# A change to a kernel

A Trainium2 kernel in raw Bass. Each change is traced through the code before it is run; then its result is given, and at the end why.

## The inputs

From the reference program:

~~~python
D_MODEL = 1024
BATCH = 1
SEQ = 512
DEPTH = 2
GRID_W = 64
CTX_LEN = 256
N_MIXERS = 4
EPS = 1e-6
NEG_INF = -1e30
CHUNK = 64
HG_HEADS = 8
HG_DK = 128
HG_DV = D_MODEL // HG_HEADS
HG_IN = 3 * HG_HEADS * HG_DK + HG_HEADS * HG_DV + D_MODEL
SSM_D_INNER = 2 * D_MODEL
SSM_HEADDIM = 64
SSM_HEADS = SSM_D_INNER // SSM_HEADDIM
SSM_GROUPS = 4
SSM_STATE = 128
SSM_CONV = 5
SSM_CONV_DIM = SSM_D_INNER + 2 * SSM_GROUPS * SSM_STATE
SSM_IN_DIM = SSM_D_INNER + SSM_CONV_DIM + 2 * SSM_HEADS
POOL_WINDOWS = (2, 4, 8, 16)
POOL_GROUP = D_MODEL // len(POOL_WINDOWS)
ATT_HEAD_DIM = 64
ATT_Q_HEADS = D_MODEL // ATT_HEAD_DIM
ATT_KV_HEADS = 4
ATT_WINDOW = 128
ATT_BLOCK = 128
ROPE_THETA = 10000.0
FFN_HIDDEN = -(-8 * D_MODEL // (3 * 256)) * 256
N_OCC = tuple((DEPTH - m + N_MIXERS - 1) // N_MIXERS for m in range(N_MIXERS))
kernel_name = "hybrid_interleaved_dit_prefix_ctx"
~~~

The reference program's inputs, by name, type and shape:

~~~text
x: float32 [1, 512, 1024]
c: float32 [1, 1024]
ctx: float32 [1, 256, 1024]
c_ctx: float32 [1024]
ada_w: float32 [2, 1024, 6144]
ada_b: float32 [2, 6144]
norm_w: float32 [2, 2, 1024]
ffn_w_in: float32 [2, 1024, 5632]
ffn_w_out: float32 [2, 2816, 1024]
final_norm_w: float32 [1024]
hg_w_in: float32 [1, 1024, 5120]
hg_lb: float32 [2, 3, 1024]
hg_norm_w: float32 [1, 128]
hg_w_out: float32 [1, 1024, 1024]
ssm_w_in: float32 [1, 1024, 5184]
ssm_conv_w: float32 [1, 5, 3072]
ssm_conv_b: float32 [1, 3072]
ssm_dt_bias: float32 [1, 2, 32]
ssm_a_log: float32 [1, 2, 32]
ssm_d: float32 [1, 32]
ssm_norm_w: float32 [1, 2048]
ssm_w_out: float32 [1, 2048, 1024]
pool_w: float32 [0, 4, 256, 256]
pool_scale: float32 [0, 1024]
att_w_qkv: float32 [0, 1024, 1536]
att_sink: float32 [0, 16]
att_w_out: float32 [0, 1024, 1024]
~~~

## The kernel

This version passes the check below. Parts that the changes do not touch are left out, as marked.

~~~python
from contextlib import ExitStack
import concourse.bass as bass
from concourse import mybir
F32 = mybir.dt.float32
F32R = mybir.dt.float32r
BF16 = mybir.dt.bfloat16
I32 = mybir.dt.int32
ALU = mybir.AluOpType
ACT = mybir.ActivationFunctionType
P = 128
D = 1024
KT = D // P
NLAT, NCTX = 512, 256
T = NLAT + NCTX
NBLK = T // P
LBLK = NLAT // P
# ... lines 17 to 36 left out
HPG = 8
HP = 64
NH = GROUPS * HPG
# ... lines 40 to 44 left out
HK = 4 * HPG
HR = HK + 2 * (NLAT // P)
# ... lines 47 to 90 left out
def memory(nc):
# ... lines 92 to 105 left out
    R = run(base,
            ("ident", (P, P)), ("ones", (P, 1)), ("mhalf", (P, 8)), ("carry", (P, 1)), ("csil", (P, KT, 2)), ("pick", (P, STRIP)), ("csnow", (P, KT, STRIP)), ("nil", (P, STRIP)),
            ("colA", (P, 97)), ("colB", (P, 96)), ("colC", (P, 120)), ("mods", (P, 2, 48, 2)), ("afac", (P, 2, 2, KT, 2)),
            ("stat", (P, 8)), ("rstd", (P, 8)), ("lb", (P, 2, HEADS)), ("oml", (P, 2, HEADS)),
            ("segm", (P, T)), ("mask0", (P, 1, CH), I32), ("mask1", (P, 1, CH), I32),
            *[(f"raw{i}", (P, PK, P)) for i in (0, 1)],
# ... lines 112 to 121 left out
    for w in ("hi", "lo"):
        run(m_at["h" + w], (f"ada{w}", (P, KT, 512)))
# ... lines 124 to 147 left out
    run(R, *[(n, (2 * NH, NBLK)) for n in ("cl", "dtb", "aneg")], ("dt", (2 * NH, T)), ("cumS", (2 * NH, T)),
        *[(n, (P, NBLK, 2 * NH)) for n in ("wT", "ecT", "dec")],
        ("own", (P, NLAT)), ("owncb", (P, LBLK)), ("ownx", (P, LBLK, HPG)), ("dtT", (P, LBLK, NH)), ("dall", (P, NH)),
# ... lines 151 to 154 left out
        ("sc0", (P, GW)), ("sc1", (P, GW)), ("yb", (P, GT, NLAT)), ("ytm", (P, LBLK, GW)),
        ("cuts", (P, NLAT), F32R), ("shifts", (P, NLAT), F32R), ("hrow", (P, NLAT), F32R), ("hsel", (P, 2 * HPG, P), F32R))
    run(m_at["yb"], *[(n, (2 * NH, T)) for n in ("dzt", "dza", "dze", "dln", "dt2")])
    run(m_at["yb"], ("yblo", (P, GT, NLAT), F32R))
    run(m_at["yb"], ("xown", (P, LBLK, GW)))
# ... lines 160 to 164 left out
    run(m_at["hhi"], ("ofin", (P, LBLK, D)))
    run(m_at["hlo"], ("xw", (P, KT, NLAT)))
    return m
def program(nc, x, c, ctx_x, c_ctx, ada_w, ada_b, norm_w, ffn_w_in, ffn_w_out, final_norm_w, hg_w_in, hg_lb,
            hg_norm_w, hg_w_out, ssm_w_in, ssm_conv_w, ssm_conv_b, ssm_dt_bias, ssm_a_log, ssm_d, ssm_norm_w,
            ssm_w_out, out):
    with ExitStack() as ctx:
        m = memory(nc)
        G = ctx.enter_context(nc.psum_tensor("G", [P, 2, 1024], F32))
        S = ctx.enter_context(nc.psum_tensor("S", [P, 4, 512], F32))
        Gq = G[:, :, :].rearrange("p s (h n) -> p (s h) n", h=2)
        Sf = S[:, :, :].rearrange("p b n -> p (b n)")
# ... lines 177 to 181 left out
        names = """clear rows xin0 xin1 xin2 xin3 xin4 xin5 adain slab0 slab1 slab2 slab3 raw0 raw1 small parked0 back0 back0q summed hgm mrow mturn modev1 place stk stkc sraw0 sraw1 ssm shi slo spd sc sv sg smid smh sml tq thi tlo segs parked1 back1 yout yin0 yin1 yin2 outd
            ident cols tpe tdve ada arows modev afac csil lbs hi lo pan took0 took1
# ... lines 184 to 186 left out
            later owns owna halo dtv dts dtl cutp hin hcon pdt dtT negm xt eq xp tap conv ytr stc sm ec sl em mm yo yd xw ds stf stb ymc ym2
# ... lines 188 to 218 left out
        def block(ap, b):
            return ap[:, b * P:(b + 1) * P]
# ... lines 221 to 254 left out
        def product_end(pe, tl, ins, rows=None):
# ... lines 256 to 324 left out
        def slab_load(sp, l, col, before, to="adaw"):
# ... lines 326 to 343 left out
        def stack_of(n):
            return S[:, 1 - n, SLAB:2 * SLAB]
# ... lines 346 to 360 left out
        def stack_zeros(pe, n, start):
            for o in range(0, P, STRIP):
                for b in (0, 1):
                    ins = pe.matmul(block(stack_of(n), b)[o:o + STRIP, :], m["nil"][:, :],
# ... lines 365 to 371 left out
        def stack_turn(pe, n):
# ... lines 373 to 375 left out
            for b in (0, 1):
                ins = pe.matmul(S[:, 1, b * STRIP:(b + 1) * STRIP], block(m["mrow1"][:, :], b), m["pick"][:, :],
                                start=True, stop=True)
            ins.then_inc(s["mturn"], 1)
        def stack_mods(dve, n):
            t, slabs = 2 * STACKED * n, (STACKED, 24 - STACKED)[n]
            dve.wait_ge(s["mturn"], n + 1)
            for b in (0, 1):
                bias = m["colB"][:, 48 + t + b:48 + t + 2 * slabs:2].rearrange("p (t a) -> p t a", a=1)
                ins = dve.tensor_tensor(m["mods"][:, 1, t + b:t + 2 * slabs:2, :],
                                        S[:, 1, b * STRIP:b * STRIP + 2 * slabs].rearrange("p (t a) -> p t a", a=2),
# ... lines 387 to 409 left out
        def rows_turn(pe, tl):
            pe.wait_ge(s["summed"], SL_HGO)
            for b in (0, 1):
                ins = pe.matmul(turned_columns(tl.slot, b), block(m["rowsum"][:, :], b), m["pick"][:, :],
# ... lines 414 to 531 left out
        def sums_pe(pe, N, e, segs):
            pe.wait_ge(s["sqd"], SQ[N] + (SQ_IN[N] if e else KT))
            for b in half_blocks(segs, e):
                ins = pe.matmul(S[:, 0, b:b + 1], block(squares_of(N)[1], b), ones[:, :], start=True, stop=True)
            ins.then_inc(s["ssum"], 1)
        def mean_half(dve, N, e, segs):
            bs = half_blocks(segs, e)
            dve.wait_ge(s["ssum"], 2 * N + e - 1)
            mean_dve(dve, S[:, 0, bs.start:bs.stop], D, bs.start)
# ... lines 541 to 545 left out
        def factors_of(segs, e):
            t0, t1 = span(segs, e)
            return S[:, 2 + e, 0:t1 - t0]
        def spread_pe(pe, K, bs, to):
            pe.wait_ge(s["rstd"], K + 1)
            for i, b in enumerate(bs):
                ins = pe.matmul(block(to, i), m["rstd"][:, b:b + 1].to_broadcast([P, P]), ident[:, :],
# ... lines 553 to 607 left out
        def by_block(ap):
            return ap.rearrange("p (b n) -> p b n", n=P)
# ... lines 610 to 622 left out
        def hg_tensor_scan(pe, v, h, step):
            pair = PAIR[(step - 1) % 2]
            bank = 2 * ((step - 1) % 2)
            if step == 1:
                pe.wait_ge(s["og0"], 1 if isinstance(h, int) and h == 0 else h)
                pe.wait_ge(took[v.slot], v.turn + 1)
                for b in range(NBLK):
                    ins = pe.transpose(block(pair, b), block(m["vT"][:, :], b), ident[:, :])
            elif step in (2, 3):
# ... lines 632 to 637 left out
                for b in range(NBLK):
                    ins = pe.transpose(block(pair, b), block(kd[d][:, :], b), ident[:, :])
# ... lines 640 to 652 left out
            elif step in (5, 6, 7):
# ... lines 654 to 659 left out
                for d, cc, bk, pos in ds_place(step - 5, step - 5):
                    o = CH * (cc % 2)
                    ins = pe.matmul(S[:, bank + bk, pos * P:(pos + 1) * P], kdtm[d][o:o + CH, cc // 2, :],
                                    m["vtm"][o:o + CH, cc // 2, :], start=True, stop=True)
            ins.then_inc(s["step"], 1)
        def hg_tensor_turn(pe, h):
            pe.wait_ge(s["osn"], h + 1)
            for b in range(NBLK):
                ins = pe.transpose(block(PAIR[0], b), block(m["osb"][:, :], b), ident[:, :])
            ins.then_inc(s["turned"], 1)
        def hg_tensor_out(pe, h, n):
# ... lines 671 to 675 left out
            elif n == NBLK - LBLK:
                for own in ("sf", "sb"):
                    pe.wait_ge(s[own], 11 * h + 11)
            to = block(PAIR[1], b)
# ... lines 680 to 688 left out
        OUT_ORDER = list(range(LBLK, NBLK)) + list(range(LBLK))
# ... lines 690 to 803 left out
        def states(dve, h, step):
            bank = 2 * ((step - 1) % 2)
            for d, cc, bk, pos in ds_place(step - 5, step - 5):
                i = ORDER[d].index(cc)
                to, new = sin[d][:, ORDER[d][i + 1], :], S[:, bank + bk, pos * P:(pos + 1) * P]
# ... lines 809 to 815 left out
        def hg_vector(dve, pn, kinds, hn_, v, vlot, h, hl):
# ... lines 817 to 829 left out
            for j in range(5):
# ... lines 831 to 884 left out
                if j == 4 and h is not None:
                    dve.wait_ge(s["osq"], h + 1)
                    dve.tensor_reduce(m["osum"][:, 0:NBLK], by_block(osq[:, :]), axis=mybir.AxisListType.X,
# ... lines 888 to 894 left out
                if j == 4 and h is not None:
                    dve.wait_ge(s["rstd"], h + (RSTD_HEADS + 1))
                    r = m["rstd"][:, 0:NBLK].rearrange("p (b a) -> p b a", a=1)
                    dve.tensor_tensor(by_block(m["osb"][:, :]), by_block(PAIR[1][:, 0:T]),
# ... lines 899 to 1391 left out
                sp.wait_ge(s["pan"], PAN_F0 + 2 * j - 1)
                slab(j)
            for p in range(len(PARTS[0])):
                at = down_at(0, p)[0]
                if p:
                    before = down_at(0, p - 1)[0]
                    def one(U, j):
                        peeled = isinstance(j, int)
                        if U.slot:
                            sp.wait_ge(s["lo"], before.n + KT)
                        if U.past(1):
                            sp.wait_ge(s["slo"], U.n * 7 + (-6))
                        r = sraw[1 - U.slot]
                        blk = j + blocks_before(0, p)
                        for h, c in ((0, 0), (1, FFN)):
                            sp.dma_start(r[:, h, :, :], cols_of(w_in, blk * P + c)).then_inc(s[f"sraw{1 - U.slot}"], 16)
                        if peeled and j == 0:
                            return
                        if p < 3 or peeled:
                            n = slab_of(p, j + (-1))
                        else:
                            n = U.half + 16 if U.c % 2 else None
                        if n is not None:
                            sp.wait_ge(s["stk"], n + (1 - n0))
                            slab(n)
                        if peeled:
                            sp.wait_ge(s["stk"], slab_of(p, j) + 1 - n0)
                            slab(slab_of(p, j))
                    pairs_of(sp, p, one)
                def down(pn, j):
                    if p and isinstance(j, int) and j == 0:
                        sp.wait_ge(s["slo"], 7 * p * PAIRS)
                    down_sync(sp, 0, pn, j, p)
                downs_of(sp, at, down)
                for j in (KT - 2, KT - 1):
                    down(at + j, j)
        def ffn1_sync(sp):
            def gate_up(pn, tl, i, cnt, ahead, p):
                gate_up_sync(sp, 1, pn, i + blocks_before(1, p))
            def down(pn, tl, j, ahead, p):
                down_sync(sp, 1, pn, j, p)
            def last(pn, tl):
                for j in (KT - 2, KT - 1):
                    down_sync(sp, 1, pn + j, j, len(PARTS[1]) - 1)
            ffn1_loop(sp, gate_up, down, last)
        SLABS = (2, 0, 3, 1)
        ada, arow = (m["adahi"], m["adalo"], m["ada0"], m["ada1"]), (m["arow0"], m["arow1"])
        def slab_sync(sp, i):
            sp.dma_start(ada[i][:, :, :],
                         ada_w[0][:, SLABS[i] * 512:(SLABS[i] + 1) * 512].rearrange("(k p) n -> p k n", p=P))\
                .then_inc(s[f"slab{i}"], 16)
        def slab_strips(pe, i):
            pe.wait_ge(s[f"slab{i}"], 16)
            strips(pe, [(S[:, i % 2, :], ada[i])]).then_inc(s["ada"], 1)
        def slab_columns(i):
            return S[:, 2 + i if i < 2 else i % 2, 0:8]
        def slab_turned_of(pe, i):
            for b in range(4):
                ins = turned(pe, slab_columns(i)[:, 2 * b:2 * b + 2], block(arow[i % 2][:, :], b))
            ins.then_inc(s["ada"], 1)
        def slab_mods(dve, i):
            t = SLABS[i] * 4
            bias = m["colB"][:, t:t + 4].rearrange("p (t a) -> p t a", a=1)
            dve.tensor_tensor(m["mods"][:, 0, t:t + 4, :], slab_columns(i).rearrange("p (t a) -> p t a", a=2),
                              bias.to_broadcast([P, 4, 2]), ALU.add).then_inc(s["modev"], 1)
        def product_first(pe, pn):
            product_begin(pe, pn, pn)
            for u in range(2 * KT + LAG[0]):
                if u < 2 * KT:
                    e, k = norm_place(0, u)
                    pe.wait_ge(s["hlo"], u + 1)
                    ins = product_block(pe, pn, pn, m["hhi"], m["hlo"], k, KT, SEGS, half=e, apart=False)
                if u == 2 * KT - 1:
                    product_end(pe, pn, ins, rows=lambda: slab_rows(pe, pn, 0))
                if u == LAG[0]:
                    product_begin(pe, pn + 1, pn + 1)
                if u >= LAG[0]:
                    e, k = norm_place(0, u - LAG[0])
                    ins = product_block(pe, pn + 1, pn + 1, m["hhi"], m["hlo"], k, KT, SEGS, half=e, apart=False)
                if u == 2:
# ... lines 1472 to 1494 stand in the diff
        N_CONST = 11 + STRIPS
        LAT = SEGS[:1]
        N2 = 2
        xpad = (m["xpad0"], m["xpad1"])
        PANELS = [("x", i) for i in range(GT)] + [("b", 0), ("c", 0)] + [("z", i) for i in range(GT)]
        CONVS = PANELS[:GT + 2]
        CONV_TILES = (DI + 2 * GROUPS * P) // P
        def ss_cols(kind, i, g):
            start = {"z": i * P, "b": BC0, "c": CC0, "x": XBC0 + i * P}[kind]
            width = P if kind in "bc" else GW
            return (g + (-1)) * width + (start + width)
        def conv_tile(kind, i, g):
            return {"x": g * GT + i, "b": g + NH // 2, "c": g + (NH // 2 + GROUPS)}[kind]
        def conv_to(kind, i):
            return {"b": m["bfm"][:, :], "c": m["cfm"][:, :]}[kind] if kind in "bc" else m["xfm"][:, i, :]
        def per_head(t, b, d, g):
            return t[:, b, bass.ds(g * HPG + d * NH, HPG)].rearrange("p (h a) -> p h a", a=1)\
                .to_broadcast([P, HPG, HP])
        def hd(ap):
            return ap.rearrange("p (h c) -> p h c", c=HP)
        DT_ACT, DT_DVE, DT_TURN = (1, 5, 7, 8), (1, 2, 3, 4, 4, 6, 7, 7, 8), (8, 7)
        def dt_scalar(act):
            act.wait_ge(s["parked1"], 16)
            pn = At(PAN_DT)
            split_hi(act, pn + 2, KT)
            zt, za, e, ln = (m[n][:, :] for n in ("dzt", "dza", "dze", "dln"))
            act.activation(as_halves(zt, T), g_tokens(pn.slot, T, P - 2 * NH), ACT.Copy)\
                .then_inc(took[pn.slot], 1)
            act.wait_ge(s["small"], 64)
            act.activation(m["aneg"][:, 1:2], m["aneg"][:, 0:1], ACT.Exp).then_inc(s["dts"], 1)
            yield
            act.wait_ge(s["dtv"], 1)
            act.activation(e, za, ACT.Abs).then_inc(s["dts"], 1)
            act.wait_ge(s["dts"], 2)
            act.activation(zt, e, ACT.Exp, scale=-1.0).then_inc(s["dts"], 1)
            act.wait_ge(s["dts"], 3)
            act.activation(ln, zt, ACT.Ln, bias=1.0).then_inc(s["dts"], 1)
            yield
            act.wait_ge(s["dtv"], DT_LOG)
            act.activation(ln, ln, ACT.Ln).then_inc(s["dts"], 1)
            yield
            act.wait_ge(s["dtv"], DT_CUT)
            for b in range(NBLK):
                ins = act.activation(block(m["dzt"][:, :], b), block(m["cumS"][:, :], b), ACT.Exp, scale=-1.0,
                                     bias=m["cl"][:, b:b + 1])
            ins.then_inc(s["dts"], 1)
            act.activation(m["cuts"][0:2 * NH, :], m["cumS"][:, 0:NLAT], ACT.Copy).then_inc(s["dts"], 1)
            yield
            act.wait_ge(s["dtv"], DT_CUT + 1)
            act.activation(m["shifts"][0:2 * NH, :], m["dln"][:, 0:NLAT], ACT.Copy).then_inc(s["dts"], 1)
            act.wait_ge(s["pdt"], 1)
            act.activation(m["ecT"][:, :, :].rearrange("p b h -> p (b h)"), PAIR[0][:, 0:NBLK * 2 * NH], ACT.Exp)
            act.activation(m["dtT"][:, :, :], PAIR[0][:, NBLK * 2 * NH:(NBLK + LBLK) * 2 * NH]
                           .rearrange("p (b h) -> p b h", h=2 * NH)[:, :, NH:2 * NH], ACT.Copy)
            act.activation(m["wT"][:, :, :].rearrange("p b h -> p (b h)"), PAIR[1][:, 0:NBLK * 2 * NH], ACT.Copy)
            act.activation(m["dec"][:, :, :].rearrange("p b h -> p (b h)"),
                           PAIR[1][:, NBLK * 2 * NH:2 * NBLK * 2 * NH], ACT.Exp).then_inc(s["dtT"], 1)
            yield
        DT_LOG, DT_CUT = 11, 16
        def dt_vector(dve):
            n = [0]
            def link(ins):
                n[0] += 1
                ins.then_inc(s["dtv"], 1)
                dve.wait_ge(s["dtv"], n[0])
            pn = At(PAN_DT)
            dve.wait_ge(s["parked1"], 16)
            split_lo(dve, pn + 2, KT)
            zt, z, ln, t2, den, iz = (m[n_][:, :] for n_ in ("dzt", "dza", "dln", "dt2", "dt", "cumS"))
            dve.wait_ge(took[pn.slot], pn.turn + 1)
            dve.wait_ge(s["small"], 64)
            link(dve.tensor_scalar(z, zt, m["dtb"][:, 0:1], None, ALU.add))
            yield
            dve.wait_ge(s["dts"], 3)
            link(dve.tensor_scalar(den, zt, 1.0, -1.0, ALU.add, ALU.add))
            link(dve.tensor_scalar(iz, den, 0.0, None, ALU.is_equal))
            link(dve.tensor_tensor(den, den, iz, ALU.add))
            yield
            link(dve.reciprocal(t2, den))
            link(dve.tensor_tensor(t2, t2, zt, ALU.mult))
# ... lines 1575 to 1617 left out
        def dt_turn(pe):
            pe.wait_ge(s["dtd"], 1)
            H2 = 2 * NH
            for to, at, src, blocks in ((PAIR[0], 0, "cumS", NBLK), (PAIR[0], NBLK, "dt", LBLK), (PAIR[1], 0, "dzt", NBLK)):
# ... lines 1622 to 1633 left out
        def ss_scalar(act, dt, ss, g, q, prev):
# ... lines 1635 to 1642 left out
            def head_start(hh):
                act.wait_ge(s["sm"], HPG * q + hh + 1)
                if hh >= 2:
                    act.wait_ge(s["yd"], HPG * q + hh - 1)
                act.activation(m[f"e{hh % 2}"][:, :], S[:, 0, :], ACT.Copy).then_inc(s["ec"], 1)
            def head_decays(hh):
                act.wait_ge(s["sl"], HPG * q + hh + 1)
                e = m[f"e{hh % 2}"][:, :]
# ... lines 1651 to 1692 left out
                if q is not None and j == 7:
                    for i_ in range(GT):
                        act.wait_ge(s["yz"], GT * q + i_ + 1)
                        if i_ >= 2:
                            act.wait_ge(s["yr"], GT * q + i_ - 1)
                        act.activation(m[f"sc{i_ % 2}"][:, :], m["yb"][:, i_, :], ACT.Square).then_inc(s["ysq"], 1)
                if ss is not None:
                    for n in ((0, 1, 2) if j == 8 else (3, 4, 5) if j == 9 else ()) if q is not None else range(6 * (j == 9)):
                        turn_out(act, g, n)
                        if q is not None and j == 9:
                            for i_ in ROWS_AT[n]:
                                row_hi(act, q, i_, m["ybhi"])
                if ss is None and j == 8:
                    for i_ in range(GT):
                        row_hi(act, q, i_, m["y3hi"])
        ROWS_AT = {3: (0,), 4: (1, 2), 5: (3,)}
        def row_hi(act, q, i_, to):
            act.wait_ge(s["yn"], q * GT + (i_ + 1))
            act.activation(to[:, i_, :], m["yb"][:, i_, :], ACT.Copy).then_inc(s["yh"], 1)
        def row_lo(dve, q, i_, hi):
            dve.wait_ge(s["yh"], q * GT + (i_ + 1))
            dve.tensor_tensor(m["yblo"][:, i_, :], m["yb"][:, i_, :], f32(hi[:, i_, :]), ALU.subtract)\
                .then_inc(s["yl"], 1)
        def turn_out(act, g, n):
            act.wait_ge(s["ytr"], 6 * g + n + 1)
            if n == 0:
                ins = act.activation(m["btm"][:, :, :].rearrange("p b n -> p (b n)"), PAIR[0][:, 0:T], ACT.Copy)
            elif n == 1:
                ins = act.activation(m["cb"][:, :], S[:, 2, :], ACT.Copy)
            else:
                ins = act.activation(m["xtm"][:, :, (n - 2) * P:(n - 1) * P],
                                     PAIR[n % 2][:, 0:T].rearrange("p (b n) -> p b n", n=P), ACT.Copy)
            ins.then_inc(s["stc"], 1)
        def chain_values(dve, q, n):
            d, k, b = chain_at(n)
            if n == 0:
                dve.wait_ge(s["stc"], 6 * q + 6)
            if k < NBLK - 1:
                dve.tensor_tensor(hd(m[f"wx{d}"][:, :]), hd(m["xtm"][:, b, :]), per_head(m["wT"], b, d, q),
                                  ALU.mult).then_inc(s["xw"], 1)
        def chain_vector(dve, q, n):
            d, k, b = chain_at(n)
            st, own = m[f"st{d}"], states_of[d]
            if 0 < n < 2 * NBLK - 1:
                chain_values(dve, q, n + 1)
            if b < LBLK:
                dve.wait_ge(s["yo"], 2 * LBLK * q + 2 * (k - 2) + d + 1)
                if k == 2 and d == 0:
                    dve.wait_ge(s["yout"], q * 32 + 16)
                if k < 4:
                    dve.tensor_tensor(hd(m["ytm"][:, b, :]), hd(S[:, 2 + d, :]),
                                      per_head(m["ecT"], b, d, q), ALU.mult).then_inc(s["ymc"], 1)
                else:
                    dve.tensor_tensor(hd(m["sc0"][:, :]), hd(S[:, 2 + d, :]),
                                      per_head(m["ecT"], b, d, q), ALU.mult).then_inc(s["ymc"], 1)
            if 0 < k < NBLK - 1:
                dve.wait_ge(own, state(q, k))
                dve.tensor_tensor(hd(st[:, :]), hd(st[:, :]), per_head(m["dec"], b, d, q), ALU.mult)\
                    .then_inc(own, 1)
            if b < LBLK and k >= 4:
                y0 = 12 * q + 4 + 4 * (k - 4) + 2 * d
                dve.wait_ge(s["ymc"], y0 + 1)
                dve.tensor_tensor(m["ytm"][:, b, :], m["ytm"][:, b, :], m["sc0"][:, :], ALU.add)\
                    .then_inc(s["ymc"], 1)
                dve.wait_ge(s["ymc"], y0 + 2)
            if k < NBLK - 1:
                dve.wait_ge(s["ds"], 2 * (NBLK - 1) * q + 2 * k + d + 1)
                if k == 0:
                    dve.tensor_copy(st[:, :], S[:, d, :]).then_inc(own, 1)
                else:
                    dve.wait_ge(own, state(q, k) + 1)
                    dve.tensor_tensor(st[:, :], st[:, :], S[:, d, :], ALU.add).then_inc(own, 1)
        def chain_tensor(pe, q, n):
            d, k, b = chain_at(n)
            if k:
                pe.wait_ge(states_of[d], state(q, k))
            if b < LBLK:
                pe.matmul(S[:, 2 + d, :], block(m["cfm"][:, :], b), m[f"st{d}"][:, :],
                          start=True, stop=True).then_inc(s["yo"], 1)
            if k < NBLK - 1:
# ... lines 1773 to 1783 stand in the diff
            dve.tensor_tensor(e, e, m["cb"][:, :], ALU.mult).then_inc(s["mm"], 1)
        def head_out(dve, q, hh):
            if hh == 0:
# ... lines 1787 to 1793 stand in the diff
                before = (ss + j + (-1) if j else prev) if ss is not None else (prev if j == 0 else None)
                kind, i = PANELS[j - 1]
                ci = CONVS.index((kind, i)) if before is not None and kind != "z" else None
                def tap(k):
                    if ci is None:
                        return
                    if k == 1:
                        dve.wait_ge(s["xp"], 6 * g + ci + 1)
                    else:
                        dve.wait_ge(s["tap"], 24 * g + 4 * ci + k - 1)
                    n = NLAT if kind == "c" else T + 2
                    dve.scalar_tensor_tensor(m["acc"][:, 0:n], xpad[ci % 2][:, k:k + n],
                                             m["colC"][:, bass.ds(conv_tile(kind, i, g) + k * CONV_TILES, 1)],
                                             m["acc"][:, 0:n], ALU.mult, ALU.add).then_inc(s["tap"], 1)
                if ss is not None and q is not None and j == 9:
                    for i_ in range(GT - 1):
                        row_lo(dve, q, i_, m["ybhi"])
                    chain_values(dve, g, 0)
                if before is not None and ss is not None:
                    split_lo(dve, before + 2, KT)
                if ss is None and j == 1:
                    split_lo(dve, prev + 2, KT)
                if ss is None and j in SO_SPLITS and j < 7:
                    split_lo(dve, At(PAN_SO + SO_SPLITS[j]), KT)
                h0 = 2 * (j - 3)
                if q is not None and 3 <= j < 7:
                    if j > 3:
                        head_out(dve, q, h0 - 2)
                    head_select(dve, q, h0)
                    head_weights(dve, q, h0)
                    if j > 3:
                        head_out(dve, q, h0 - 1)
                for u in range(4):
                    if q is not None and j < 3:
                        chain_vector(dve, q, 4 * j + u)
                    if q is not None and 3 <= j < 7 and u == 3:
                        head_select(dve, q, h0 + 1)
                    tap(u + 1)
                if q is None:
                    for _ in range(DT_DVE.count(j)):
                        next(dt)
                if q is not None and 3 <= j < 7:
                    head_weights(dve, q, h0 + 1)
                if q is not None and j == 7:
                    if ss is None:
                        split_lo(dve, At(PAN_SO + SO_SPLITS[j]), KT)
                    head_out(dve, q, HPG - 2)
                    head_out(dve, q, HPG - 1)
                    for i_ in range(GT):
                        yb = m["yb"][:, i_, :]
                        dve.wait_ge(s["ytt"], GT * q + i_ + 1)
                        dve.tensor_tensor(yb, S[:, i_, :], m["z"][:, bass.ds(q % 2, 1), i_, :].rearrange("p a t -> p (a t)"),
                                          ALU.mult).then_inc(s["yz"], 1)
                    total = m["wx0"][:, :]
                    for i_ in range(1, GT):
                        dve.wait_ge(s["ysq"], GT * q + i_ + 1)
                        if i_ > 1:
                            dve.wait_ge(s["yr"], GT * q + i_)
                        dve.tensor_tensor(total, m["sc0"][:, :] if i_ == 1 else total, m[f"sc{i_ % 2}"][:, :], ALU.add)\
                            .then_inc(s["yr"], 2 if i_ == 1 else 1)
                if q is not None and j == 8:
                    dve.wait_ge(s["ysum"], q + 1)
                    mean_dve(dve, group_sums(ss)[:, 0:LBLK], GW)
                    if ss is None:
                        split_lo(dve, At(PAN_SO + SO_SPLITS[j]), KT)
                    dve.wait_ge(s["rbc"], q + (RBC_GROUPS + 1))
                    for i_ in range(GT):
                        yb = m["yb"][:, i_, :]
                        dve.scalar_tensor_tensor(yb, yb, m["colA"][:, bass.ds(q * GT + (COL_SN + i_), 1)],
                                                 group_factors(ss), ALU.mult, ALU.mult).then_inc(s["yn"], 1)
                if ss is not None and j == 9:
                    if q is None:
                        chain_values(dve, g, 0)
                    chain_values(dve, g, 1)
                if ss is not None and q is not None and j == 9:
                    row_lo(dve, q, GT - 1, m["ybhi"])
                if ss is None and j == 8:
                    for i_ in range(GT):
                        row_lo(dve, q, i_, m["y3hi"])
        def group_sums(ss):
            return S[:, 0, :] if ss is None else Gq[:, 1, :]
        def group_factors(ss):
            return S[:, 1, :] if ss is None else Gq[:, 3, :]
# ... lines 1877 to 1879 left out
        def ss_between(pe, ss, g, q, j, k):
            if q is not None:
                if j < 3 and k % 2 == 0:
                    chain_tensor(pe, q, 4 * j + k // 2)
                if 3 <= j < 7:
                    hh = 2 * (j - 3) + k // 4
                    if k % 4 == 1 + (hh == 0):
                        heads_seg(pe, q, hh)
                    elif k % 4 == 3 and hh:
                        heads_y(pe, q, hh - 1)
                if (j, k) == (7, 3):
                    heads_y(pe, q, HPG - 1)
                if (j, k) == (7, 5):
                    pe.wait_ge(s["ym2"], HPG * q + HPG)
                    for i_ in range(GT):
                        for b in range(LBLK):
                            ins = pe.transpose(block(S[:, i_, :], b), m["ytm"][:, b, i_ * P:(i_ + 1) * P], ident[:, :])
                        ins.then_inc(s["ytt"], 1)
                if (j, k) == ((8, 1) if ss is None else SUMS_BESIDE):
                    pe.wait_ge(s["yr"], GT * q + GT)
                    for b in range(LBLK):
                        ins = pe.matmul(group_sums(ss)[:, b:b + 1], block(m["wx0"][:, :], b), ones[:, :],
                                        start=True, stop=True)
                    ins.then_inc(s["ysum"], 1)
                if (j, k) == ((8, 4) if ss is None else SPREAD_BESIDE):
                    spread_pe(pe, q + RSTD_GROUPS, range(LBLK), group_factors(ss))
                if ss is not None and (j, k) == (9, KT - 1):
                    pe.wait_ge(s["yn"], q * GT + GT)
            elif (j, k) == DT_TURN:
                dt_turn(pe)
            turns = TURNS_FIRST if q is None else TURNS
            if g is not None and (j, k) in turns:
                n = turns[j, k]
                if n == 0:
                    pe.wait_ge(s["conv"], 6 * g + 6)
                    if q is None:
                        pe.wait_ge(s["dtT"], 1)
                    else:
                        pe.wait_ge(s["yz"], q * GT + GT)
                    for b in range(NBLK):
                        ins = pe.transpose(block(PAIR[0], b), block(m["bfm"][:, :], b), ident[:, :])
                elif n == 1:
                    for b in range(LBLK):
                        ins = pe.matmul(block(S[:, 2, :], b), block(m["bfm"][:, :], b), block(m["cfm"][:, :], b),
                                        start=True, stop=True)
                else:
                    pe.wait_ge(s["stc"], 6 * g + n - 1)
                    for b in range(NBLK):
                        ins = pe.transpose(block(PAIR[n % 2], b), block(m["xfm"][:, n - 2, :], b), ident[:, :])
                ins.then_inc(s["ytr"], 1)
        def ss_tensor(pe, beside, ss, g, q, prev):
            for j, (kind, i) in enumerate(PANELS):
                if q is None and j == 0:
                    continue
                if ss is not None:
                    product(pe, ss + j, ss + j, m["hhi"], m["hlo"], KT, LAT if kind in "zc" else SEGS,
                            between=lambda k: ss_between(pe, ss, g, q, j, k))
                else:
                    for k in range(KT):
                        ss_between(pe, None, None, q, j, k)
                        for _ in range(SO_BESIDE.get((j, k), 0)):
                            next(beside)
        def head_rows(pool, g):
            hs = slice(g * HPG, (g + 1) * HPG)
            for e in (0, 1):
                for d in (0, 1):
                    r = (2 * e + d) * HPG
                    pool.dma_start(m["hrow"][r:r + HPG, :], cut_park[e, d, hs, :]).then_inc(s["hin"], 16)
                    pool.dma_start(m["hsel"][HK + e * LBLK:HK + (e + 1) * LBLK, d * HPG:(d + 1) * HPG, :],
                                   shift_park[e, d, hs, :].rearrange("h (b t) -> b h t", t=P)).then_inc(s["hin"], 16)
        def own_tokens(pool, q):
            def step(n, ins):
                ins.then_inc(s["owns"], 1)
                pool.wait_ge(s["owns"], 11 * q + n)
            def heads(ap):
                return ap.rearrange("p (b a) -> p b a", a=1).to_broadcast([P, LBLK, HPG])
            pool.wait_ge(s["stc"], 6 * q + 2)
            step(1, pool.tensor_tensor(by_block(m["own"][:, :]), by_block(m["cb"][:, :]),
                                       ident[:, :].rearrange("p (a t) -> p a t", a=1).to_broadcast([P, LBLK, P]), ALU.mult))
            half = P // 2
            for n in range(7):
                own = by_block(m["own"][:, :])
                to = m["owncb"][:, :].rearrange("p (b a) -> p b a", a=1) if half == 1 else own[:, :, 0:half]
                step(2 + n, pool.tensor_tensor(to, own[:, :, 0:half], own[:, :, half:2 * half], ALU.add))
                half //= 2
            step(9, pool.tensor_tensor(m["ownx"][:, :, :], m["dtT"][:, :, q * HPG:(q + 1) * HPG], heads(m["owncb"][:, :]),
                                       ALU.mult))
            step(10, pool.tensor_tensor(m["ownx"][:, :, :], m["ownx"][:, :, :],
                                       m["dall"][:, q * HPG:(q + 1) * HPG].rearrange("p (a h) -> p a h", a=1)
                                       .to_broadcast([P, LBLK, HPG]), ALU.add))
            pool.wait_ge(s["stc"], 6 * q + 6)
            pool.wait_ge(s["yout"], q * 32 + 16)
            step(11, pool.tensor_tensor(m["xown"][:, :, :].rearrange("p b (h c) -> p (b h) c", c=HP),
                                       m["xtm"][:, 0:LBLK, :].rearrange("p b (h c) -> p (b h) c", c=HP),
                                       m["ownx"][:, :, :].rearrange("p b (h a) -> p (b h) a", a=1)
                                       .to_broadcast([P, LBLK * HPG, HP]), ALU.mult))
            pool.wait_ge(s["ymc"], 12 * q + 12)
            for bs in (slice(0, 2), slice(2, 4)):
                pool.tensor_tensor(m["ytm"][:, bs, :], m["ytm"][:, bs, :], m["xown"][:, bs, :], ALU.add)\
                    .then_inc(s["owna"], 1)
        def heads_seg(pe, q, hh):
            if hh == 0:
                for d in (0, 1):
                    pe.wait_ge(states_of[d], state(q, NBLK - 1))
# ... lines 1984 to 2002 stand in the diff
            one(At(PAN_SS), 0, None, None)
            with eng.Fori(0, GROUPS - 1) as i:
                one(At(PAN_SS + 10, i * 5), i + 1, i, At(PAN_SS + 9, i * 5))
            one(None, None, GROUPS - 1, At(PAN_SO - 1))
        SO_FIRST = 4
        SO_PANELS = [(j, half) for half in (0, 1) for j in range(SO_FIRST)] \
            + [(j, half) for j in range(SO_FIRST, KT) for half in (0, 1)]
        SO_SPLITS = {3: 2, 5: 3, 7: 4, 8: 5}
        SO_BESIDE = {**{at: 1 for at in ((1, 4), (1, 5), (1, 6), (1, 7), (2, 0), (2, 2), (2, 4), (2, 6))},
                     **{(j, k): 1 for j in range(3, 7) for k in range(0, KT, 2) if (j, k) != (3, 2)}, (3, 1): 1,
                     (7, 0): 1, (7, 1): 1, (7, 5): 2, (7, 6): 2, (7, 7): 3,
                     (8, 3): 1, **{(8, k): 2 for k in (5, 6, 7)}}
        y_hi, y_lo = Tiles(m["yhi"], m["y3hi"]), Tiles(m["ylo"], m["yblo"])
        def so_bank(j):
            return j // 2 if j < SO_FIRST else 0
        def so_begin(pe, n):
            j, half = SO_PANELS[n]
            product_begin(pe, At(PAN_SO + n), At(TIL_SO + j), first=(half == 0 and so_bank(j) == 0))
        def y_need(pe, half, k):
            t = half * KT + k
            if t < (GROUPS - 1) * GT:
                pe.wait_ge(s[f"yin{t // GT}"], 32)
            else:
                pe.wait_ge(s["yl"], t + 1)
        def so_block(pe, n, k):
            j, half = SO_PANELS[n]
            y_need(pe, half, k)
            ins = product_block(pe, At(PAN_SO + n), At(TIL_SO + j), y_hi, y_lo, k, KT, LAT, half * KT,
                                first=(half == 0), last=(half == 1), bank=so_bank(j))
            if k == KT - 1:
                ins.then_inc(s["pan"], 1)
        def so_beside(pe):
            for n in range(SO_FIRST):
                so_begin(pe, n)
                for k in range(KT):
                    so_block(pe, n, k)
                    yield
            for n in (SO_FIRST, SO_FIRST + 1):
                so_begin(pe, n)
                for k in range(KT // 2):
                    so_block(pe, n, k)
                    yield
        def so_tensor(pe):
            for n in range(SO_FIRST, 2 * KT - 2):
                beside = n < SO_FIRST + 2
                if not beside:
                    so_begin(pe, n)
                for k in range(KT // 2 if beside else 0, KT):
                    so_block(pe, n, k)
            product_ending(pe, 3, *ends(3)[0:2], y_hi, y_lo, KT, LAT, lambda i, k: y_need(pe, i, k), (0, KT),
                           used=(GROUPS - 1) * GT - KT - 1)
        FINAL = ((0, 0), (1, 0), (0, 1), (1, 1), (2, 0), (3, 0), (2, 1), (3, 1))
        def final_bank(n):
            return (S[:, 1, :], S[:, 2, :], Gq[:, 2, :], Gq[:, 0, :], S[:, 3, :], S[:, 1, :], S[:, 2, :], Gq[:, 3, :])[n]
        def final_turn(pe, n):
            b, q = FINAL[n]
            slots = [tl.slot for tl in ends(4)[1]]
            assert slots == [1, 0]
            if n in (2, 3):
                pe.wait_ge(s["gat"], PART[4] + n - 1)
            if n == 5:
                pe.wait_ge(s["fa"], 1)
            if n == 6:
                pe.wait_ge(s["fv"], 1)
            if n == 7:
                last = ends(4)[1][0]
                pe.wait_ge(took[last.slot], last.turn + 1)
            pe.wait_ge(s["fx"], 6 if q == 0 else 8 if b < 2 else 10)
            for j in range(4):
                ins = pe.transpose(block(final_bank(n), j), block(m["xw"][:, 4 * q + j, :], b), ident[:, :])
            ins.then_inc(s["ft"], 1)
        def final_out(n):
            b, q = FINAL[n]
            return m["ofin"][:, b, q * BANK:(q + 1) * BANK], m["rstd"][:, b:b + 1]
        def final_act(act, n):
            to, r = final_out(n)
            act.wait_ge(s["ft"], n + 1)
            act.wait_ge(s["rstd"], RSTD[4] + FINAL[n][0] // 2 + 1)
            act.activation(to, final_bank(n), ACT.Identity, scale=r).then_inc(s["fa"], 1)
        def final_dve(dve, n):
# ... lines 2083 to 2089 left out
        def l1_sync(sp):
# ... lines 2091 to 2104 left out
            sp.wait_ge(s["outd"], 16 * LBLK)
        def l1_pool(pool):
# ... lines 2107 to 2128 left out
            for i_, (rows, to, n, cols) in enumerate(((slice(0, HK), m["hsel"][0:HK, :, :], P, 2 * HPG),
                                      (slice(HK, HR), m["hrow"][HK:HR, :].rearrange("p (b t) -> p b t", t=P), P, LBLK))):
# ... lines 2131 to 2137 left out
            for g in range(GROUPS):
# ... lines 2139 to 2152 left out
                if g < GROUPS - 1:
                    pool.wait_ge(s["sm"], HPG * (g + 1))
                    head_rows(pool, g + 1)
                if g == GROUPS - 1:
                    pool.wait_ge(s["em"], HPG * g + 1)
                    pool.dma_start(m["x1"][:, :, 0:NLAT], x_park).then_inc(s["back1"], 16)
                rsqrt_pool(pool, RSTD_GROUPS + g, LBLK)
# ... lines 2160 to 2216 left out
        def _(sp):
# ... lines 2218 to 2229 left out
            for b in range(NBLK):
                src = x[0] if b < LBLK else ctx_x[0]
                b0 = b if b < LBLK else b - LBLK
# ... lines 2233 to 2343 left out
        def _(dve):
# ... lines 2345 to 2351 left out
            dve.memset(S[:, 0:2, :], 0.0).then_inc(s["clear"], 1)
            dve.wait_ge(s["tpe"], 1)
            dve.tensor_copy(m["colA"][:, :], S[:, 2, 0:97]).then_inc(s["cols"], 1)
            dve.tensor_copy(m["colB"][:, :], S[:, 2, 128:224])
            dve.tensor_copy(m["colC"][:, :], S[:, 2, 256:376])
            dve.tensor_copy(m["colD"][:, :, :, :].rearrange("p d r h -> p (d r h)"), S[:, 2, 384:432])\
# ... lines 2358 to 2385 left out
            for i in (0, 1):
                dve.wait_ge(s["ada"], i + 1)
                dve.tensor_copy(arow[i][:, :], S[:, i, :]).then_inc(s["modev"], 1)
            for i in (0, 1):
                dve.wait_ge(s["ada"], i + 3)
                slab_mods(dve, i)
# ... lines 2392 to 2418 left out
        def _(pe):
            pe.wait_ge(s["ident"], 1)
            pe.wait_ge(s["rows"], 160)
            for name, n, at in (("rowA", 97, 0), ("rowB", 96, 128), ("rowC", 120, 256), ("rowD", 48, 384)):
                ins = pe.transpose(S[:, 2, at:at + n], m[name][:, :], ident[0:n, 0:n])
# ... lines 2424 to 2439 left out
            for i in (0, 1):
                pe.wait_ge(s["modev"], i + 1)
                slab_turned_of(pe, i)
# ... lines 2443 to 2445 left out
            for e in (0, 1):
                b0 = half_blocks(SEGS, e).start
                for b in half_blocks(SEGS, e):
                    ins = pe.matmul(block(factors_of(SEGS, e), b - b0), m["rstd"][:, b:b + 1].to_broadcast([P, P]),
# ... lines 2450 to 2479 left out
~~~

## The check

Each version is built for the chip and then run in the instruction-level simulator with its race detector on. The run must end, and the outputs must be finite and agree with the reference within bounds. A version can fail by a data race, a semaphore race, a deadlock, NaN or inf, wrong values, a read of memory that it has not written, or a refusal by the build. The simulator fills memory that was never written with NaN and refuses most reads of bytes that still belong to an earlier tile. The race detector takes semaphore waits and drains, with what follows from them, as order. Queue order serves between TensorE's matmuls and transposes, except in the row-tile case below; on another engine it does not order a compute instruction's write after an earlier compute instruction's read, whatever the distance. It also counts as data races, when nothing orders them, two engines on one PSUM bank and 32-partition quadrant, reads included; two matmuls from different row tiles of one tiling mode into one bank and quadrant; and two Pool instructions in which different Q7 cores both read or both write the same 16 partitions, the cores being counted from each operand's start partition. A wait on an engine's compute instruction covers its earlier compute instructions. Most reads of SBUF or PSUM bytes last written under another tensor's name are refused, padding included.

## Change 1, to the kernel above

~~~diff
--- before.py
+++ after.py
@@ -1472,23 +1472,20 @@
                     slab_strips(pe, 2)
                 if u == 4:
                     slab_strips(pe, 3)
-                if u == 5:
-                    pe.wait_ge(s["arows"], 1)
-                    slab_turned_of(pe, 2)
-                if u == 7:
-                    pe.wait_ge(s["arows"], 2)
-                    slab_turned_of(pe, 3)
+                    for i in (2, 3):
+                        pe.wait_ge(s["arows"], i - 1)
+                        slab_turned_of(pe, i)
             product_end(pe, pn + 1, ins)
         def first_rows(act, v):
-            if v in (5, 7):
-                i = (v - 5) // 2
+            if v in (6, 8):
+                i = (v - 6) // 2
                 act.wait_ge(s["ada"], 5 + i)
                 act.activation(arow[i][:, :], S[:, i, :], ACT.Copy).then_inc(s["arows"], 1)
         def first_mods(dve, v):
-            if v in (7, 8):
-                dve.wait_ge(s["ada"], v)
-                slab_mods(dve, v - 5)
             if v == 8:
+                for i in (2, 3):
+                    dve.wait_ge(s["ada"], 5 + i)
+                    slab_mods(dve, i)
                 dve.wait_ge(s["modev"], 6)
                 factors(dve, 0, 0, 4, KT)
         N_PICK = 1 + STRIPS
@@ -1773,11 +1770,13 @@
                 pe.wait_ge(s["xw"], 2 * (NBLK - 1) * q + 2 * k + d + 1)
                 pe.matmul(S[:, d, :], m["btm"][:, b, :], m[f"wx{d}"][:, :],
                           start=True, stop=True).then_inc(s["ds"], 1)
+        def later_bank(hh):
+            return 3 if hh % 2 else 1
         def head_select(dve, q, hh):
             dve.wait_ge(s["ec"], HPG * q + hh + 1)
             dve.memset(m["carry"][:, :], 0.0)
             dve.copy_predicated(by_block(m[f"e{hh % 2}"][:, :]), m["later"][:, :, :].to_broadcast([P, LBLK, P]),
-                                by_block(S[:, 1, :])).then_inc(s["sl"], 1)
+                                by_block(S[:, later_bank(hh), :])).then_inc(s["sl"], 1)
         def head_weights(dve, q, hh):
             dve.wait_ge(s["em"], HPG * q + hh + 1)
             e = m[f"e{hh % 2}"][:, :]
@@ -1787,7 +1786,7 @@
                 dve.wait_ge(s["owna"], 2 * q + 2)
             dve.wait_ge(s["yd"], HPG * q + hh + 1)
             yt = m["ytm"][:, :, hh * HP:(hh + 1) * HP]
-            dve.tensor_tensor(yt, yt, S[:, 2 + hh % 2, 0:LBLK * HP].rearrange("p (b c) -> p b c", c=HP),
+            dve.tensor_tensor(yt, yt, S[:, 2, 0:LBLK * HP].rearrange("p (b c) -> p b c", c=HP),
                               ALU.add).then_inc(s["ym2"], 1)
         def ss_vector(dve, dt, ss, g, q, prev):
             for j in range(len(PANELS)):
@@ -1984,19 +1983,23 @@
                 pe.wait_ge(s["hcon"], 2)
                 pe.wait_ge(s["hin"], 128 * q + 128)
             else:
-                pe.wait_ge(s["sl"], HPG * q + hh)
+                pe.wait_ge(s["ec"], HPG * q + hh)
+                if hh == 1:
+                    pe.wait_ge(s["ymc"], 12 * q + 12)
+                else:
+                    pe.wait_ge(s["sl"], HPG * q + hh - 1)
             for d in (0, 1):
-                ins = pe.matmul(S[:, d, :], m["hsel"][0:HR, d * HPG + hh, :], m["hrow"][0:HR, :], start=True, stop=True)
+                ins = pe.matmul(S[:, later_bank(hh) if d else 0, :], m["hsel"][0:HR, d * HPG + hh, :], m["hrow"][0:HR, :], start=True, stop=True)
             ins.then_inc(s["sm"], 1)
         def heads_y(pe, q, hh):
             r = hh % 2
             pe.wait_ge(s["mm"], HPG * q + hh + 1)
-            if hh < 2:
+            if hh == 0:
                 pe.wait_ge(s["ymc"], 12 * q + 12)
             else:
-                pe.wait_ge(s["ym2"], HPG * q + hh - 1)
+                pe.wait_ge(s["ym2"], HPG * q + hh)
             for b in range(LBLK):
-                ins = pe.matmul(S[:, 2 + r, b * HP:(b + 1) * HP], block(m[f"e{r}"][:, :], b),
+                ins = pe.matmul(S[:, 2, b * HP:(b + 1) * HP], block(m[f"e{r}"][:, :], b),
                                 m["xtm"][:, b, hh * HP:(hh + 1) * HP], start=True, stop=True)
             ins.then_inc(s["yd"], 1)
         def ss_all(eng, one):
~~~

### Trace

1. Hunks in order.
- `product_first`: `slab_turned_of` for slabs 2 and 3 moves from u = 5 and 7 to u = 4. It touches `arow0`/`arow1`, S banks 0 and 1, and `arows` and `ada`.
- `first_rows`: ACT copies at v = 6 and 8 instead of 5 and 7 (`ada`, `arows`, `arow`).
- `first_mods`: both `slab_mods` run on DVE at v = 8 (`ada`, `modev`, `mods`).
- `later_bank`: new helper, 1 for even heads and 3 for odd heads. `head_select` reads that bank.
- `head_out`: reads S bank 2 always.
- `heads_seg`: waits on `ec`, then on `ymc` (hh = 1) or `sl` at hh-1. Its d = 1 product goes to `later_bank(hh)`.
- `heads_y`: writes bank 2 always. It waits for `ymc` at hh = 0 and otherwise for `ym2` at hh.

2. `ada` counts. Strips 0 and 1 give 1 and 2, and turns 0 and 1 give 3 and 4 (`dve.wait_ge(s["ada"], i + 3)`). Strips 2 and 3 give 5 and 6, and turns 2 and 3 give 7 and 8. The new PE order is strips(2) at u = 2, then strips(3), turn 2 and turn 3 at u = 4, so the numbers are unchanged. ACT waits 5 and 6, DVE waits 7 and 8: consistent.

3. Banks in the same hunk. Strips 2 and 3 fill S0 and S1 (`S[:, i % 2, :]`), and ACT reads them after `ada` 5 and 6. Turn 2 writes `slab_columns(2)` = S0 after `arows` 1, so ACT's read is over. Turn 3 writes S1 after `arows` 2. DVE reads S0 after 7 while PE may write S1, a different bank. `arow0` is overwritten by ACT after `ada` 5, later on the PE than turn 0, which read it (turns 0 and 1 stand before the product). Data order holds.

4. Can the early PE stall form a cycle? PE at u = 4 has needed only `hlo` ≥ 5 and now sits until ACT reaches v = 8. ACT at v = 6 needs `ada` 5 and at v = 8 needs `ada` 6; both are issued before the stall. DVE must supply `hlo` 3 and 5 before its v = 8. The old kernel demanded more: its turn 3 at u = 7 needed `hlo` 8 before DVE could pass `ada` 8 at v = 8. So units 0 to 7 were already finished by then, and this side is looser now.

5. The other side: DVE at v = 8 now waits for `ada` 8, hence `arows` 2, hence ACT's call at v = 8 rather than 7. `factors(dve, 0, 0, 4, KT)` comes only afterwards. If ACT calls `first_rows(act, 8)` before its own work on unit 8, the chain is open-ended: ACT needs only units up to 7. If the call follows an ACT step that needs the k ≥ 4 factors, it is a cycle. The calling loop is left out. `first_mods` has the same form and at v = 8 prepares the factors for what follows, which suggests a call ahead of the unit for both, but no printed line settles ACT's call. It remains a risk.

6. `heads_seg`, bank reuse, taking q = 0. hh = 0 writes S0 and S1 as before. hh = 1 writes S0 after `ec` ≥ 1 (`head_start(0)` has copied S0) and S3 after `ymc` ≥ 12. Is 12 the end of the chain's reads of S3? k = 2, 3 give 4 increments, and k = 4, 5 give two each for two directions, 8 more. The last, y0 + 2 with y0 = 10, is the add after the last read of `S[:, 2 + d, :]`. Yes.
hh = 2 writes S0 after `ec` ≥ 2 and S1 after `sl` ≥ 1, the select of head 0, the last reader of S1. hh = 7 waits `ec` ≥ 7 and `sl` ≥ 6; head 5 was the last reader of S3. Each parity closes.

7. Reader side. `head_select(hh)` waits `ec` ≥ hh + 1, which ACT raises after `sm` ≥ hh + 1, so both products have landed. DVE may read S1 for head 0 while PE writes S0 and S3 for head 1; ACT has left S0 by `ec`. No two engines share a bank.

8. `heads_y` in bank 2. hh = 0 waits `ymc` 12, so the chain has left S2. hh = 1 waits `ym2` ≥ 1, raised by `head_out(0)` after reading S2; hh = 7 waits `ym2` ≥ 7. The four matmuls each use `start=True` on separate columns and none accumulates, so clearing bits over the bank costs no data, per the Trainium skill's PSUM page.

9. Does the tighter `ym2` wait close a cycle? PE order: (3,2) seg0, (3,5) seg1, (3,7) y0, (4,1) seg2, (4,3) y1, (4,5) seg3, (4,7) y2, on to (6,7) y6, (7,3) y7. DVE order: j = 3 select0, weights0, select1, weights1; j = 4 out0, select2, weights2, out1, select3, weights3; j = 5 out2 and so on; j = 7 out6, out7.
y1 needs out0, which needs `yd` 1 = y0 and `owna` 2. Pool's `own_tokens` waits on `stc`, `yout` and `ymc`, none produced by panel 4. y2 needs out1, after weights2, which needs seg2 and `yd` ≥ 1 for ACT's `head_start(2)`; all precede it.

10. Odd-numbered y products cross to the next DVE iteration: y3 at (5,3) needs out2 at j = 5, after `split_lo(before + 2)` for ss + 6, in the two-slot rotation the slot of ss + 4. Panel 4 ended before (5,0). y5 needs out4 at j = 6 in the same way, after panel 5.
In the last group, j = 5 splits output panel 3, which frees with panel 1: eight `SO_BESIDE` steps lie in (3,0), (3,1), (3,4), (3,6) and (4,0), (4,2), (4,4), (4,6), before y3. At j = 7 `SO_SPLITS[7]` is 4, freeing with panel 2, complete at (6,6), before y7 at (7,3). No cycle.

11. The relaxed seg waits: `ec` at hh and `sl` at hh-1 are weaker than the old `sl` at hh. The `ymc` wait at hh = 1 comes from DVE work in j < 3. No new blockage.

12. After the heads, transposes into S0 to S3 wait `ym2` ≥ 8(q+1). out7 follows select7 on S3 and select6 on S1, and select7 waited for the last `ec` on S0. All banks are free. The seg matmuls keep K = HR = 40 from partition 0, as before, so among themselves they bring no second row tile into bank 3.

13. Legality: `copy_predicated` and the adds keep one PSUM tensor input each, the same shape in another bank. `later_bank` takes Python integers in every call. No buffer grows.

14. Weighing: the head pipeline closes throughout. Its riskiest new access is seg1 into S3, closed by `pe.wait_ge(s["ymc"], 12 * q + 12)`. The only open point is ACT's v = 8 copy against DVE's v = 8 wait, a possible deadlock if the unseen call stands late. The symmetrical form of the two callbacks favours an early call. The forecast is a pass.

Verdict before the run: it passes the check (chance of passing: 75 in 100).

### Result

The version passed the check.

## Why change 1 passed

A near version failed with a data race:

~~~text
PsumBankConflict: PSUM bank conflict (core 0): DVE READ(S) and the earlier PE WRITE(S) both use PSUM bank 6, partitions 0-31, and nothing orders them: the earlier instruction is PE instruction #7552 and engine DVE is only synchronized with PE instructions through #7522.
Prior Instruction I-15843 :  PE Matmult out=[dt.float32@S_set+1472:[[2048, 128], [1, 64]]] in=[dt.float32@xtm_205_set+1600:[[3072, 128], [1, 64]], dt.float32@e1_208_set+384:[[512, 128], [1, 128]]] start_tensor_calc=True stop_tensor_calc=True tile_size=(128, 128) tile_position=(0, 0)  update:S[s_yd]++1
[cut]
~~~

From that version to this one:

~~~diff
--- before.py
+++ after.py
@@ -1787,5 +1787,5 @@
             dve.wait_ge(s["yd"], HPG * q + hh + 1)
             yt = m["ytm"][:, :, hh * HP:(hh + 1) * HP]
-            dve.tensor_tensor(yt, yt, S[:, 2, hh % 2 * LBLK * HP:(hh % 2 + 1) * LBLK * HP].rearrange("p (b c) -> p b c", c=HP),
+            dve.tensor_tensor(yt, yt, S[:, 2, 0:LBLK * HP].rearrange("p (b c) -> p b c", c=HP),
                               ALU.add).then_inc(s["ym2"], 1)
         def ss_vector(dve, dt, ss, g, q, prev):
@@ -1995,10 +1995,10 @@
             r = hh % 2
             pe.wait_ge(s["mm"], HPG * q + hh + 1)
-            if hh < 2:
+            if hh == 0:
                 pe.wait_ge(s["ymc"], 12 * q + 12)
             else:
-                pe.wait_ge(s["ym2"], HPG * q + hh - 1)
+                pe.wait_ge(s["ym2"], HPG * q + hh)
             for b in range(LBLK):
-                ins = pe.matmul(S[:, 2, (r * LBLK + b) * HP:(r * LBLK + b + 1) * HP], block(m[f"e{r}"][:, :], b),
+                ins = pe.matmul(S[:, 2, b * HP:(b + 1) * HP], block(m[f"e{r}"][:, :], b),
                                 m["xtm"][:, b, hh * HP:(hh + 1) * HP], start=True, stop=True)
             ins.then_inc(s["yd"], 1)
~~~

The place most easily broken is S bank 2, which now takes the y product of every head, so each must wait for DVE's read of the one before. The line that keeps it right is `pe.wait_ge(s["ym2"], HPG * q + hh)` in `heads_y`. `head_out` raises `ym2` by 1 per head, on its own read of bank 2, so the product of head hh starts only after the read of head hh-1 has ended. In turn `dve.wait_ge(s["yd"], HPG * q + hh + 1)` holds the read until the product has landed.

The near version split bank 2 into two column halves by parity and kept `ym2` at `HPG * q + hh - 1`. Bytes were then disjoint, but the product of an odd head could run while DVE read the even head before it. Its message shows that: a PE write at `S_set+1472` from `e1_208_set`, updating `s_yd`, against a DVE read in bank 6, with nothing ordering them. The read is likely `head_out` of the preceding even head.

The deciding rule, one bank and quadrant for one engine at a time, comes from the check's text, the message and the Trainium skill's PSUM page. In the kernel before the change, `S[:, 2 + r, ...]` put neighbouring heads in different banks, so the looser wait was enough.

On a chip. No chip run of this version is shown, and a pass in the simulator leaves that open.

The trace in hindsight. The forecast was right. Step 8 decided it: `ym2` ≥ 1 at hh = 1 and ≥ 7 at hh = 7 each follow the preceding head's read; steps 6 and 7 close the select banks.

Step 12's "K = HR = 40" holds: `HK = 4 * HPG` is 32 and `HR = HK + 2 * (NLAT // P)` adds 2 · 4. 

Steps 4, 5 and 14 rested on the left-out loop that calls `first_rows` and `first_mods`; step 5's reading, "a call ahead of the unit for both", was a guess. The pass settles the open doubt: no deadlock arises at v = 8 in the simulator.

To carry over. When two PSUM products that alternated between banks are put into one bank, check that the writer waits for the other engine's read of the immediately preceding product, since disjoint columns of one bank and quadrant still conflict.
